# A change to a kernel

A Trainium2 kernel in raw Bass. Each change is traced through the code before it is run; then its result is given, and at the end why.

## The inputs

From the reference program:

~~~python
D_MODEL = 1024
BATCH = 1
SEQ = 256
DEPTH = 1
D_MIX = D_MODEL
GLA_HEADS = 4
GLA_DV = (D_MIX // 2) // GLA_HEADS
GLA_DK = GLA_DV // 2
GLA_LOWRANK = 16
GLA_TAU = 16.0
GLA_CHUNK = 16
ATT_HEADS = 8
ATT_HD = (D_MIX - GLA_HEADS * GLA_DV) // ATT_HEADS
DILATIONS = ((128, 1), (512, 4), (2048, 16))
ATT_BLOCK = 128
N_GROUPS = 4
EXPERTS_PER_GROUP = 8
N_EXPERTS = N_GROUPS * EXPERTS_PER_GROUP
TOP_K = 2
D_FF_EXPERT = 512
MOE_BLOCK = 128
EPS = 1e-6
GLA_QK = GLA_HEADS * GLA_DK
GLA_V = GLA_HEADS * GLA_DV
ATT_W = ATT_HEADS * ATT_HD
IN_SIZES = (GLA_QK, GLA_QK, GLA_V, GLA_V, GLA_LOWRANK, ATT_W, ATT_W, ATT_W)
IN_SPLITS = tuple(sum(IN_SIZES[:i + 1]) for i in range(len(IN_SIZES) - 1))
IN_COLS = sum(IN_SIZES)
CTX_LEN = 256
GRID_W = 64
CHUNK = 64
HG_DK = 128
HG_HEADS = D_MODEL // HG_DK
HG_DV = D_MODEL // HG_HEADS
HG_FDIM = HG_HEADS * HG_DK
HG_VDIM = HG_HEADS * HG_DV
ML_HEADS = 4
ML_DV = D_MODEL // ML_HEADS
ML_DK = ML_DV // 2
ML_QKDIM = ML_HEADS * ML_DK
def setup_inputs(seed=0):
    out = dict(first_inputs(seed))
    for name, value in second_inputs(seed + 1).items():
        if name != "x":
            out[name + "_2"] = value
    return out
def setup_inputs(seed=0):
    import zlib
    import numpy as np
    out = dict(_drawn_inputs(seed))
    spreads = {}
    factors = {'router_group_b': 6.566,
     'router_expert_b': 3.429,
     'ctx_2': 2.771,
     'b_ada_2': 2.693,
     'norm1_g_2': 8.0,
     'norm2_g_2': 11.787,
     'hg_lb_logits_2': 6.852,
     'hg_norm_g_2': 8.0,
     'ml_conv_b_2': 64.0,
     'ml_norm_g_2': 44.694,
     'b_group_2': 20.003,
     'b_router_2': 46.504,
     'final_norm_g_2': 7.995,
     'ml_conv_w_2': 6.702}
    for name, (base, spread) in spreads.items():
        noise = np.random.default_rng([zlib.crc32(name.encode()), seed]).standard_normal(out[name].shape)
        drawn = base * np.exp(spread * noise) if base else spread * noise
        out[name] = jnp.asarray(drawn.astype(out[name].dtype))
    for name, factor in factors.items():
        out[name] = (out[name] * factor).astype(out[name].dtype)
    return out
~~~

## The kernel

This version passes the check below. Parts that the changes do not touch are left out, as marked.

~~~python
from contextlib import ExitStack, contextmanager
import concourse.bass as bass
from concourse import mybir
ALU = mybir.AluOpType
ACT = mybir.ActivationFunctionType
AX_X = mybir.AxisListType.X
F32 = mybir.dt.float32
I32 = mybir.dt.int32
U8 = mybir.dt.uint8
P = 128
D = 1024
T = 256
TT = T // P
KD = D // P
EPS = 1e-6
BANK = 512
LEVELS = (1, 2, 4, 8, 16, 32, 64)
GH, GDK, GDV, GLR = 4, 64, 128, 16
AH, AHD = 8, 64
HH, HDK, HDV = 8, 128, 128
MH, MDK, MDV = 4, 128, 256
# ... lines 22 to 24 left out
FF = 512
# ... lines 26 to 30 left out
        self.sem, self.n = sem, 0
# ... lines 32 to 38 left out
def phase(nc, tag):
    sems = []
    with ExitStack() as st:
        def sb(name, shape, dt=F32):
            return st.enter_context(nc.sbuf_tensor(tag + name, shape, dt))
        def sem(name):
            sems.append(nc.alloc_semaphore(tag + name))
            return sems[-1]
# ... lines 47 to 49 left out
def setup(nc, stack):
    c = Core()
    c.nc = nc
    def sb(name, shape, dt=F32):
        return stack.enter_context(nc.sbuf_tensor(name, shape, dt))
    c.ring = sb("weight_ring", [P, 6, KD * FF])
    c.h = sb("residual", [P, TT, D])
    c.ident = sb("ident", [P, P])
# ... lines 58 to 64 stand in the diff
    c.gain2 = sb("mixer_2_gain", [P, 2, KD])
    c.bias2 = sb("mixer_2_gate_bias", [P, 3, HH])
    c.wg, c.bg = sb("mlstm_gate_w", [P, KD, 16]), sb("mlstm_gate_b", [16, 1])
# ... lines 68 to 70 left out
    c.ps = stack.enter_context(nc.psum_tensor("ps", [P, 8, BANK], F32))
# ... lines 72 to 74 left out
    def arrivals(tag, n):
        return [stack.enter_context(nc.semaphore(f"{tag}{i}")) for i in range(n)]
# ... lines 77 to 84 left out
def both_ways(eng, dst, src, sem):
    nonc = dict(allow_slow_non_contiguous=True)
    eng.dma_start(dst[:, 0, :], by_col(src), **nonc).then_inc(sem, 16)
    eng.dma_start(dst[:, 1, :], src.rearrange("o (p k) -> p (o k)", k=KD), **nonc).then_inc(sem, 16)
def load_small(c, eng, t):
# ... lines 90 to 94 left out
    for i, a in enumerate((O_HQ, O_HF, O_HF + D)):
        eng.dma_start(c.bias2[:, i, :], by_col(b[:, a:a + D]), **nonc).then_inc(c.s_small, 16)
    eng.dma_start(c.bM[:], by_col(b[:, O_MQ:O_MQ + D]), **nonc).then_inc(c.s_small, 16)
# ... lines 98 to 100 left out
    for i, a in enumerate((O_P11, O_P12)):
        eng.dma_start(c.bP[:, i, :], by_col(b[:, a:a + D]), **nonc).then_inc(c.s_small, 16)
def piece(c, slot, n=FF, k=KD):
    return c.ring[:, slot, 0:k * n].rearrange("p (k n) -> p k n", k=k)
def load_one(c, sp, sems, u, which, W, e=None, third=None):
# ... lines 106 to 108 left out
        src = W[2][0, e].rearrange("o (p k) f -> p o (k f)", k=KF)
    else:
        src = W[which][0, e].rearrange("o (p k) f -> p o (k f)", k=KD)
    dst = c.ring[:, slot, :] if u < 2 else third[:, which, :]
# ... lines 113 to 118 left out
def mixer1(c, t, mod):
    nc, ps, h = c.nc, c.ps, c.h
    with phase(nc, "m1_") as (st, sb, sem):
        NLV = len(LEVELS) + 1
# ... lines 123 to 125 left out
        nT = sb("nT", [P, KD, T])
# ... lines 127 to 133 left out
        qT = sb("qT", [P, 2, T])
# ... lines 135 to 137 left out
        az = sb("az", [P, 2, T])
# ... lines 139 to 146 left out
        AT = sb("AT", [P, GH, 4, P])
        cnt = sb("cnt", [P, TT, T])
        add = sb("add", [P, TT, T])
# ... lines 150 to 155 left out
        catG, catA = nT[:, 0:4], nT[:, 4:8]
# ... lines 157 to 159 left out
        pick = sb("mod_pick", [P, 2])
        brow = sb("mod_bias_rows", [NC, P])
        each = sb("mod_each", [NC, NC, 2])
# ... lines 163 to 169 stand in the diff
        junk = Dl[:].rearrange("p x c n -> p (x c n)")
        s_x, s_gain, s_lrw, s_gn = [sem(f"x_in{i}") for i in range(TT)], sem("gain_in"), sem("lowrank_in"), sem("gla_gain_in")
        s_w = [sem(f"w_in{i}") for i in range(6)]
        s_zero, s_ident, s_iota, s_dist, s_AT0 = (sem(x) for x in ("half_made", "ident_made", "iota_made", "dist_made", "AT_zeroed"))
        s_sq, s_stat, s_rstd, s_n = sem("squares"), sem("stat"), sem("rstd"), sem("normed")
        s_tr, s_nTa, s_nTd = sem("transposed"), sem("nT_even"), sem("nT_odd")
        s_proj, s_evac = sem("proj_done"), sem("proj_taken")
        s_az, s_ln = sem("az"), sem("lnz")
        s_D, s_E, s_M = sem("D_ready"), sem("E_ready"), sem("M_ready")
        s_A, s_Atk = sem("A_done"), sem("A_taken")
# ... lines 180 to 199 left out
        for s_, x in zip((3, 4, 0, 1, 2, 5), [WO, WO + 1] + read_order[NX - 6:]):
# ... lines 201 to 209 left out
        def _(sp):
# ... lines 211 to 228 left out
        def _(pool):
# ... lines 230 to 253 left out
        def _(pe):
# ... lines 255 to 261 left out
            def project(j, ks=range(KD)):
# ... lines 263 to 272 left out
                else:
                    if kind == "lr":
                        pe.wait_ge(s_lrw, 48)
                    for k in ks:
                        if j == 0 and k % 2 == 0:
                            pe.wait_ge((s_nTa, s_nTd)[(k // 2) % 2], k // 4 + 1)
                        first, end = k == 0, k == KD - 1
# ... lines 280 to 305 left out
            def weighted_values():
                pe.wait_ge(s_PTe, len(PT_GROUPS))
                pe.wait_ge(s_evac, NJ)
                for hh in range(4):
                    for it in range(TT):
                        for jt in range(it + 1):
                            for par in range(2):
                                a = 2 * hh + par
                                p = PT1[:, a, :] if jt else PT0[:, a, it * P:(it + 1) * P]
                                at = (hh % 2) * T + it * P
# ... lines 316 to 438 left out
        def _(act):
# ... lines 440 to 455 left out
            def take(j):
# ... lines 457 to 459 left out
                if kind == "T":
                    dst = (aqT, akT)[x][:, i, :] if x < 2 else (qT, kT)[i // 2][:, i % 2, :]
                    scale = GDK ** -0.5 if x == 2 and i < 2 else 1.0
                    ins = act.activation(dst, ps[:, bank, 0:T], ACT.Copy, scale=scale)
                elif kind == "N":
                    dst = {3: gr, 4: gv, 5: av}[x][:, i, :]
# ... lines 466 to 480 left out
            def level(l):
                L = 2 ** (l - 1)
# ... lines 483 to 503 left out
            for g, (it, jt, half) in enumerate(PT_GROUPS):
                act.wait_ge(s_PT, g + 1)
                hs = slice(half * 4, half * 4 + 4)
                dst = PT1[:, hs, :] if jt else PT0[:, hs, it * P:(it + 1) * P]
# ... lines 508 to 535 left out
            act.activation(c.modc[:].rearrange("p r k -> p k r"), sums[:, 0:2 * KD, :], ACT.Copy).then_inc(s_modc, 1)
            act.activation(mcol[:], sums[:, 2 * KD:NC, 0], ACT.Copy).then_inc(s_modc, 1)
            for tt in range(TT):
                act.wait_ge(s_ctr, tt + 1)
                act.activation(catG[:, :, tt * P:(tt + 1) * P], ps[:, 2 + tt, :].rearrange("p (k n) -> p k n", k=4), ACT.Copy).then_inc(s_cT, 1)
            act.wait_ge(s_rtr, 1)
            act.activation(mrow[:], ps[0:4 * KD, 0, 0:P], ACT.Copy).then_inc(s_mrow, 1)
# ... lines 543 to 546 left out
        def _(dve):
# ... lines 548 to 552 left out
            dve.tensor_scalar(stat[:, 0, 0:TT], stat[:, 0, 0:TT], 1.0 / D, EPS, ALU.mult, ALU.add).then_inc(s_stat, 1)
# ... lines 554 to 558 left out
            dve.tensor_copy(each[:], c.ident[0:NC, 0:NC][:, :, None].to_broadcast([NC, NC, 2])).then_inc(s_pick, 1)
            dve.wait_ge(s_gain, 16)
            for b in (1, 3):
                dve.wait_ge(s_tr, b + 1)
                for k in (2 * b, 2 * b + 1):
                    ins = dve.tensor_scalar(nT[:, k, :], ps[:, b, (k % 2) * T:(k % 2 + 1) * T], gcol[:, k:k + 1], None, ALU.mult)
                ins.then_inc(s_nTd, 1)
            dve.wait_ge(s_dist, 2)
            for tt in range(TT):
                dd = (dist, part)[tt]
                ct, mt, tmp = cnt[:, tt, :], add[:, tt, :], sq[:, 0:T]
                m4, m16 = sq[:, 512:768].bitcast(I32), sq[:, 768:1024].bitcast(I32)
# ... lines 571 to 574 left out
                link(dve.scalar_tensor_tensor(tmp, m4, 0.0, tmp, ALU.is_equal, ALU.add))
                link(dve.scalar_tensor_tensor(tmp, m16, 0.0, tmp, ALU.is_equal, ALU.add))
                link(dve.tensor_tensor(ct, ct, tmp, ALU.mult))
                link(dve.tensor_scalar(mt, ct, 0.0, -1e30, ALU.is_equal, ALU.mult))
# ... lines 579 to 590 stand in the diff
                                        add[:, 0, 0:P][:, None, :].to_broadcast([P, 4, P]), ALU.add)
            ins.then_inc(s_Stk, 1)
            def take_s1(half):
                dve.wait_ge(s_S, half + 2)
                for par in range(2):
                    a = 4 * half + par
                    ins = dve.tensor_tensor(S1[:, a:a + 3:2, :], ps[:, (2, 0)[half] + par, :].rearrange("p (q n) -> p q n", q=2),
                                            add[:, 1, :][:, None, :].to_broadcast([P, 2, T]), ALU.add)
                ins.then_inc(s_Stk, 1)
            def shift(it):
                s, w = ((S0[:], P), (S1, T))[it]
                link(dve.tensor_reduce(amax[:, it, :], s, AX_X, ALU.max))
                dve.tensor_tensor(s, s, amax[:, it, :][:, :, None].to_broadcast([P, AH, w]), ALU.subtract).then_inc(s_sub, 1)
            def weights(it):
                s, w = ((S0[:], P), (S1, T))[it]
                dve.wait_ge(s_exp, it + 1)
                link(dve.tensor_tensor(s, s, cnt[:, it, 0:w][:, None, :].to_broadcast([P, AH, w]), ALU.mult))
                link(dve.tensor_reduce(den[:, it, :], s, AX_X, ALU.add))
                link(dve.reciprocal(den[:, it, :], den[:, it, :]))
                dve.tensor_tensor(s, s, den[:, it, :][:, :, None].to_broadcast([P, AH, w]), ALU.mult).then_inc(s_P, 1)
# ... lines 611 to 619 left out
            dve.scalar_tensor_tensor(az[:], zT[:], -1.0, zT[:], ALU.mult, ALU.max).then_inc(s_az, 1)
# ... lines 621 to 628 left out
            def differences(l):
                L = 2 ** (l - 1)
# ... lines 631 to 635 left out
            def gather_diag(l):
                dve.wait_ge(s_A, l + 1)
                mask = c.mask_d[:] if l == 0 else c.mask_f[:, min(l, len(LEVELS)) - 1, :]
# ... lines 639 to 647 left out
            for l in range(1, NLV + 1):
                L = 2 ** (l - 1)
# ... lines 650 to 679 left out
def context(c, t, sb, sem, nT, sq, wide):
    ps = c.ps
# ... lines 682 to 703 left out
    for g, (kind, _) in enumerate(groups):
# ... lines 705 to 711 left out
    V = big[:].rearrange("p (t d) -> p t d", t=TT)
    raw = big[0:16, 0:T]
    LI, LF, az = (big[0:MH, (2 * i + 1) * T:(2 * i + 3) * T].rearrange("p (d n) -> p d n", d=2) for i in range(3))
# ... lines 715 to 718 left out
    XW = T + 2
# ... lines 720 to 722 left out
    K = Kc
# ... lines 724 to 740 left out
    s_pad, s_cv, s_sg, s_kc, s_kd = (sem("ctx_" + a) for a in ("padded", "conv", "conv_sig", "keys", "hg_keys"))
# ... lines 742 to 787 left out
    def act_rows(act):
        act.wait_ge(s_gm, 2)
        for b in range(4):
            act.wait_ge(s_xt, b + 1)
            for k in (2 * b, 2 * b + 1):
                ins = act.activation(nT[:, k, :], ps[:, b, (k % 2) * T:(k % 2 + 1) * T], ACT.Identity,
                                     scale=mcol[:, 0, k:k + 1], bias=c.modc[:, 1, k:k + 1])
# ... lines 795 to 819 left out
    def pe_early(pe, i):
        for what, g in early[i]:
            kind, a = groups[g]
            if what == "gate_cols":
                pe.wait_ge(s_ex, 2)
                o = pe_bank(pe, what, g, 6)
                for tile in range(TT):
                    for d in range(2):
                        at = (tile * 2 + d) * MH
                        mm = pe.matmul(o[:, at:at + MH], LF[:, d, tile * P:(tile + 1) * P], c.ident[0:MH, 0:MH], start=True, stop=True)
                mm.then_inc(s_fill[6], 1)
            elif what in ("mk_tr", "hf_tr"):
# ... lines 832 to 837 left out
                for h2 in range(2):
                    for tile in range(TT):
                        at = (h2 * TT + tile) * P
# ... lines 841 to 932 left out
        link = lambda ins: c.vch(dve, ins)
        link(dve.memset(Vm[:, :, MDV:VW], 1.0))
        dve.memset(Xc, 0.0).then_inc(s_pad, 1)
    def dve_step(dve, i):
        link = lambda ins: c.vch(dve, ins)
# ... lines 938 to 983 left out
        if i in at_step and groups[at_step[i]][0] in ("mk", "hf"):
# ... lines 985 to 988 left out
            if kind == "mk":
                for j in range(2):
                    ch = 2 * a + j
                    src, dst = Xc[:, j * XW:j * XW + T + 4], Kc[:, j, :]
# ... lines 993 to 1017 left out
def moe(c, t, w, last):
    nc, ps, h = c.nc, c.ps, c.h
    with phase(nc, w["tag"]) as (st, sb, sem):
# ... lines 1021 to 1030 left out
        nT = sb("nT", [P, KD, T])
# ... lines 1032 to 1054 left out
        gate = sb("gate", [P, 2, TT])
# ... lines 1056 to 1067 left out
        wide = sb("wide", [P, 8, P])
# ... lines 1069 to 1080 left out
        halves = gT[:, 0:2, :].rearrange("p a n -> p (a n)")
# ... lines 1082 to 1085 left out
        s_tr, s_nTa, s_nTd, s_lg, s_lgtk = sem("tr"), sem("nT_even"), sem("nT_odd"), sem("lg_done"), sem("lg_taken")
# ... lines 1087 to 1089 left out
        s_table, s_pad, s_part, s_ptk = sem("block_table"), sem("router_padded"), sem("logit_parts"), sem("parts_taken")
# ... lines 1091 to 1096 left out
        s_silu, s_xg, s_y = sem("silu_done"), sem("x_transposed"), sem("y_taken")
# ... lines 1098 to 1167 left out
        def _(pool):
# ... lines 1169 to 1184 left out
        def _(pe):
# ... lines 1186 to 1232 left out
            def expert(i, q, u):
# ... lines 1234 to 1255 left out
                first, second = known and i == 0, known and i == 1
# ... lines 1257 to 1298 left out
        def _(act):
# ... lines 1300 to 1358 left out
        def _(dve):
# ... lines 1360 to 1532 left out
            dve.tensor_scalar(stat[:, 0, 0:TT], stat[:, 0, 0:TT], 1.0 / D, EPS, ALU.mult, ALU.add).then_inc(s_stat, 1)
# ... lines 1534 to 1536 left out
            for tt in range(TT):
                dst = n[:, tt, :] if last else h[:, tt, :]
                dve.scalar_tensor_tensor(by_m(dst), acc(tt, 0, 4), stat[:, 1, tt:tt + 1], by_m(frow[:]), ALU.mult, ALU.mult).then_inc(s_end, 1)
# ... lines 1540 to 1545 left out
def mixer2(c, t, mod):
    nc, ps, h = c.nc, c.ps, c.h
    with phase(nc, "m2_") as (st, sb, sem):
        NLV = len(LEVELS) + 1
# ... lines 1550 to 1553 left out
        S, C, mctx, lb, oml = c.S, c.C, c.mctx, c.lb, c.oml
        nT = sb("nT", [P, KD, T])
        nTp = sb("nTp", [P, KD, T])
        yaT = sb("yaT", [P, KD, T])
        qT = yaT
        FT = sb("FT", [P, 4128 + 2048])
        Qb = sb("Q", [P, 2 * HH * T])
        Vb = sb("V", [P, TT * D])
        misc = sb("misc", [P, 1536])
        s4, s5 = c.ring[:, 4, :], c.ring[:, 5, :]
        n = Qb[:, 0:2 * D].rearrange("p (t d) -> p t d", t=TT)
        F = FT[:, 0:4096].rearrange("p (d a n) -> p d a n", d=2, a=HH)
# ... lines 1566 to 1573 stand in the diff
        hrow, sqs = misc[:, 0:D], misc[:, D:D + 512]
        X = FT[:, 0:8 * PADW].rearrange("p (a n) -> p a n", a=8)
        QK = FT[:, 2080:4128].rearrange("p (a n) -> p a n", a=8)
        LI, LF, az, MM = (FT[0:MH, 4128 + 512 * i:4128 + 512 * i + 512].rearrange("p (d n) -> p d n", d=2) for i in range(4))
        raw = FT[0:16, 4128 + 1536:4128 + 1536 + T]
# ... lines 1579 to 1582 left out
        gate_m = Qb[:, 0:2 * D].rearrange("p (t n) -> p t n", t=TT)
        y_m = Qb[:, 2 * D:4 * D].rearrange("p (t n) -> p t n", t=TT)
        sel = misc[0:MH, D:D + 512].rearrange("p (a n) -> p a n", a=MH)
        grow_m = misc[:, 0:D]
        den = sb("den_", [P, 1])
        pre = s4.rearrange("p (x a n) -> p x a n", x=2, a=KD)
        A = S[:].rearrange("p d n -> p (d n)").rearrange("p (a n) -> p a n", a=KD)
        ybT = Vb[:].rearrange("p (a n) -> p a n", a=KD)
        yT = FT[:, 0:2048].rearrange("p (a n) -> p a n", a=KD)
        tmp = FT[:, 2080:2592].rearrange("p (b n) -> p b n", b=2)
        g1, hx = FT[:, 2592:3616], FT[:, 3616:4128]
# ... lines 1594 to 1596 left out
        nbT = sb("nbT", [P, 3, HH])
        mark = sb("mark", [P, 1])
        bv = sb("bv", [P, 2, 512])
# ... lines 1600 to 1604 left out
        s_bv, s_bvu, s_hrow, s_grow, s_g1 = [sem(f"bv_in{i}") for i in range(2)], sem("bv_used"), sem("hrow_in"), sem("grow_in"), sem("g1_in")
        s_es, s_eg = sem("expert_scale_in"), sem("expert_gain")
        s_gm, s_stat, s_rstd, s_n, s_tr, s_nT, s_nTp = (sem(a) for a in ("gain", "stat", "rstd", "normed", "n_tr", "nT", "nT_permuted"))
# ... lines 1608 to 1613 stand in the diff
        s_x, s_xtk, s_cv, s_qk, s_v, s_vtk, s_gate = (sem("ml_" + a) for a in ("qk", "qk_taken", "conv", "qk_silu", "tok", "tok_taken", "gate"))
        s_tri, s_kq, s_mbk, s_mx, s_E, s_pt, s_num, s_r, s_cmb = (sem("ml_" + a) for a in (
            "tri", "kq", "M_row", "max_done", "E", "PT", "num", "r", "combined"))
# ... lines 1617 to 1627 stand in the diff
        NF = 24
        def slot_of(p):
            return p % 4
# ... lines 1631 to 1649 left out
        def _(sp):
# ... lines 1651 to 1666 left out
        def _(pool):
            link = lambda ins: c.pch(pool, ins)
            b = t["b_in_2"]
            def bias_row(q):
                a = M2_PIECES[(6, 7, 8, 9, 12, 13, 14, 15)[q]][1]
                pool.dma_start(bv[:, q % 2, :], row_view(b, a, a + 512)).then_inc(s_bv[q % 2], 16)
# ... lines 1673 to 1677 left out
            pool.dma_start(hrow, row_view(t["hg_norm_g_2"], 0, D)).then_inc(s_hrow, 16)
# ... lines 1679 to 1684 left out
                               pattern=[[-1, P]], channel_multiplier=1).then_inc(s_tri, 1)
            pool.wait_ge(s_nT, 8)
            pool.tensor_copy(nTp[:].rearrange("p k (q r) -> p k q r", r=ROWS),
# ... lines 1688 to 1698 stand in the diff
            pool.wait_ge(s_iM, 4)
            pool.memset(X, 0.0).then_inc(s_pad, 1)
            for q in range(4, 6):
                pool.wait_ge(s_bvu, q - 1)
                bias_row(q)
            pool.wait_ge(s_ys, 1)
            pool.tensor_tensor(stat[:, 1, :], stat[:, 0, :], c.neg_half[:], ALU.pow).then_inc(s_yr, 1)
            pool.wait_ge(s_y, 2)
            pool.dma_start(grow_m, row_view(t["ml_norm_g_2"], 0, D)).then_inc(s_grow, 16)
            pool.wait_ge(s_o, 4)
            pool.memset(Vm[:, :, :, MDV:VW], 1.0).then_inc(s_tri, 1)
            both_ways(pool, escale, mod[0:1, 4 * D:5 * D], s_es)
# ... lines 1711 to 1716 left out
            pool.dma_start(g1, row_view(mod, 2 * D, 3 * D)).then_inc(s_g1, 16)
# ... lines 1718 to 1723 left out
        def _(pe):
            pe.wait_ge(s_n, 2)
            for b in range(4):
# ... lines 1727 to 1729 left out
                mm.then_inc(s_tr, 1)
            pe.wait_ge(s_nT, 8)
            for j in range(8):
                w = arrived(pe, j // 4) if j % 4 == 0 else w
                for k in range(KD):
                    mm = pe.matmul(ps[:, (j + 4) % 8, 0:T], w[:, k, (j % 4) * P:(j % 4 + 1) * P], nT[:, k, :], start=(k == 0), stop=(k == KD - 1))
                mm.then_inc(s_q, 1)
            def forget(j):
                w = arrived(pe, 2 + j // 4) if j % 4 == 0 else piece(c, slot_of(2 + j // 4))
                if j < 4:
                    pe.wait_ge(s_qtk, j + 1)
                else:
                    pe.wait_ge(s_ptk, j - 3)
                for k in range(KD):
                    mm = pe.matmul(ps[:, 4 + j % 4, 0:T], w[:, k, (j % 4) * P:(j % 4 + 1) * P], nT[:, k, :], start=(k == 0), stop=(k == KD - 1))
                mm.then_inc(s_p, 1)
# ... lines 1746 to 1791 stand in the diff
                    pe.wait_ge(s_xtk, j - 2)
                for k in range(KD):
                    mm = pe.matmul(ps[:, 1 + j % 3, 0:T], w[:, k, (j % 4) * P:(j % 4 + 1) * P], nTp[:, k, :], start=(k == 0), stop=(k == KD - 1))
                mm.then_inc(s_x, 1)
            pe.wait_ge(s_nTp, 1)
            pe.wait_ge(s_Atk, NU)
# ... lines 1798 to 1802 left out
            pe.wait_ge(s_ttk, 8)
# ... lines 1804 to 1808 left out
            pe.wait_ge(s_iM, 4)
            pe.wait_ge(s_rows, 2)
            for hg in range(2):
                for tile in range(TT):
                    this = slice(tile * P, (tile + 1) * P)
                    for q in range(4):
                        a = hg * 4 + q
                        o = ps[:, 4 + 2 * hg + tile, q * P:(q + 1) * P]
# ... lines 1817 to 1823 stand in the diff
            def values(j):
                i, tile = 12 + j // 2, j % 2
                w = arrived(pe, i) if tile == 0 else piece(c, slot_of(i))
                if j >= 4:
                    pe.wait_ge(s_vtk, j - 3)
                elif j == 1:
# ... lines 1830 to 1845 left out
            for q, src in enumerate((LI, az, LF)):
                for tile in range(TT):
                    for d in range(2):
                        at = ((q * TT + tile) * 2 + d) * MH
# ... lines 1850 to 1879 left out
            for m, (d, a) in enumerate(munits):
# ... lines 1881 to 1883 left out
                for tile in range(TT):
                    this = slice(tile * P, (tile + 1) * P)
# ... lines 1886 to 1891 left out
                    pe.matmul(ps[:, 5 + 2 * (e % 2), 0:VW], QK[:, a, this], C[:, d, a, :], start=True, stop=True).then_inc(s_num, 1)
# ... lines 1893 to 1923 left out
        def _(act):
            act.wait_ge(s_gm, 2)
            for b in range(4):
                act.wait_ge(s_tr, b + 1)
                for k in (2 * b, 2 * b + 1):
# ... lines 1929 to 1934 stand in the diff
            for j in range(2 * HH):
                d, a = divmod(j, HH)
                act.wait_ge(s_p, j + 1)
# ... lines 1938 to 1943 stand in the diff
                act.wait_ge(s_x, j + 1)
                act.activation(X[:, j, 2:2 + T], ps[:, 1 + j % 3, 0:T], ACT.Identity, bias=bM[:, j:j + 1]).then_inc(s_xtk, 1)
            act.wait_ge(s_g, 1)
            act.wait_ge(s_iM, 4)
# ... lines 1948 to 1951 left out
            act.activation(LI, ps[0:MH, 0, :].rearrange("p (d n) -> p d n", d=2), ACT.Copy).then_inc(s_rows, 1)
            act.activation(LF, ps[0:MH, 4, :].rearrange("p (d n) -> p d n", d=2), ACT.Copy).then_inc(s_rows, 1)
# ... lines 1954 to 1956 left out
            c.ach(act, act.activation(az, az, ACT.Exp, scale=-1.0))
            act.activation(az, az, ACT.Ln, bias=1.0).then_inc(s_ln, 1)
# ... lines 1959 to 1961 left out
            for d in range(2):
                act.activation(az[:, d, :], MM[:, d, :], ACT.Exp, scale=-1.0, bias=mctx[:, d, :]).then_inc(s_ex, 1)
            act.activation(LF, LF, ACT.Exp).then_inc(s_ex, 1)
            for b in range(4):
                act.wait_ge(s_ytr, b + 1)
                act.activation(yaT[:, 2 * b:2 * b + 2, :].rearrange("p k n -> p (k n)"), ps[:, 4 + b, :], ACT.Copy).then_inc(s_ya, 1)
            act.wait_ge(s_cv, 8)
            act.activation(QK, QK, ACT.Silu).then_inc(s_qk, 1)
            act.wait_ge(s_vtk, 8)
            act.activation(gate_m, gate_m, ACT.Sigmoid).then_inc(s_gate, 1)
            def exps(m):
                d, a = munits[m]
                act.wait_ge(s_mx, m + 1)
                for jt in range(TT):
                    act.activation(Et[:, m % 2, jt, :], Et[:, m % 2, jt, :], ACT.Exp, scale=-1.0, bias=cols[:, 0, jt, d, a:a + 1]).then_inc(s_E, 1)
            def take_filler(f):
# ... lines 1978 to 1980 left out
                if i < 4:
                    at = 4 * (i // 2) + j
# ... lines 1983 to 1987 left out
            for m, (d, a) in enumerate(munits):
                for tile in range(TT):
# ... lines 1990 to 1993 left out
                    act.activation(r[:, e % 2, :], ps[:, 5 + 2 * (e % 2), 0:VW], ACT.Copy, scale=cols[:, 1, tile, d, a:a + 1]).then_inc(s_r, 1)
# ... lines 1995 to 2002 left out
            for b in (0, 2):
                act.wait_ge(s_ymt, b + 1)
                for x in range(2):
                    act.activation(ybT[:, 2 * b + x, :].rearrange("p (r q) -> p q r", r=ROWS),
                                   ps[:, 4 + b, x * T:(x + 1) * T].rearrange("p (q r) -> p q r", r=ROWS), ACT.Copy).then_inc(s_yb, 1)
        @block.vector
        def _(dve):
            link = lambda ins: c.vch(dve, ins)
            dve.tensor_scalar(stat[:, 0, 0:TT], c.hsq[:], 1.0 / D, EPS, ALU.mult, ALU.add).then_inc(s_stat, 1)
            dve.wait_ge(s_rstd, 1)
# ... lines 2013 to 2064 stand in the diff
                    dve.wait_ge(s_bv[q % 2], 16 * (q // 2) + 16)
# ... lines 2066 to 2113 stand in the diff
                link(dve.tensor_scalar(dst, src[:, 0:T], cw[:, 0, j:j + 1], cb[:, j:j + 1], ALU.mult, ALU.add))
                for w in range(1, CONV_W):
                    ins = dve.scalar_tensor_tensor(dst, src[:, w:w + T], cw[:, w, j:j + 1], dst, ALU.mult, ALU.add)
# ... lines 2117 to 2121 left out
            dve.scalar_tensor_tensor(az, LF, -1.0, LF, ALU.mult, ALU.max).then_inc(s_az, 1)
# ... lines 2123 to 2126 left out
            link(dve.tensor_tensor(LF, LF, az, ALU.subtract))
            one = c.ones[0:MH, 0:1].to_broadcast([MH, T])
# ... lines 2129 to 2138 left out
            for hg in range(2):
                for tile in range(TT):
                    dve.wait_ge(s_o, 2 * hg + tile + 1)
# ... lines 2142 to 2147 left out
            dve.wait_ge(s_silu, 1)
# ... lines 2149 to 2153 left out
            for tile in range(TT):
                yv = y[:, tile, :].rearrange("p (a n) -> p a n", a=HH)
                link(dve.tensor_tensor(yv, yv, stat[:, 1, tile * 8:tile * 8 + 8][:, :, None].to_broadcast([P, HH, HDV]), ALU.mult))
                dve.tensor_tensor(y[:, tile, :], y[:, tile, :], gate[:, tile, :], ALU.mult).then_inc(s_y, 1)
            for a in range(MH):
                link(dve.tensor_copy(sel[:, a, :], c.ident[0:MH, a:a + 1].to_broadcast([MH, P])))
            def values(j):
# ... lines 2161 to 2164 left out
                if j < 4:
                    dst = Vm[:, tile, 2 * q:2 * q + 2, 0:MDV]
                    dve.tensor_tensor(dst, ps[:, j % 4, :].rearrange("p (a n) -> p a n", a=2),
                                      bv[:, q % 2, :].rearrange("p (a n) -> p a n", a=2), ALU.add).then_inc(s_vtk, 1)
                else:
                    dst = gate_m[:, tile, (q - 2) * 512:(q - 2) * 512 + 512]
# ... lines 2171 to 2197 left out
            for m, (d, a) in enumerate(munits):
# ... lines 2199 to 2202 left out
                for tile in range(TT):
                    this = slice(tile * P, (tile + 1) * P)
# ... lines 2205 to 2208 left out
                for tile in range(TT):
# ... lines 2210 to 2215 left out
                    dst = y_m[:, tile, a * MDV:(a + 1) * MDV]
# ... lines 2217 to 2254 left out
            for half in range(2):
                cs = slice(half * 512, half * 512 + 512)
# ... lines 2257 to 2264 left out
def two_blocks(nc, t, mod):
    with ExitStack() as stack:
        c = setup(nc, stack)
        mixer1(c, t, mod)
        with ExitStack() as st:
            c.S = st.enter_context(nc.sbuf_tensor("ctx_S", [P, 2, D], F32))
            c.C = st.enter_context(nc.sbuf_tensor("ctx_C", [P, 2, MH, MDV + 1], F32))
            c.mctx = st.enter_context(nc.sbuf_tensor("ctx_m", [MH, 2, 1], F32))
            c.lb, c.oml = (st.enter_context(nc.sbuf_tensor(n, [P, 2, HH], F32)) for n in ("hg_low", "hg_span"))
# ... lines 2274 to 2298 left out
~~~

## The check

Each version is built for the chip and then run in the instruction-level simulator with its race detector on. The run must end, and the outputs must be finite and agree with the reference within bounds. A version can fail by a data race, a semaphore race, a deadlock, NaN or inf, wrong values, a read of memory that it has not written, or a refusal by the build. The simulator fills memory that was never written with NaN and refuses most reads of bytes that still belong to an earlier tile.

## Change 1, to the kernel above

~~~diff
--- before.py
+++ after.py
@@ -58,7 +58,7 @@
     c.ones = sb("ones", [P, P])
     c.neg_half = sb("neg_half", [P, 16])
     c.mask_f = sb("mask_f", [P, 7, P], U8)
-    c.mask_b = sb("mask_b", [P, 7, P], U8)
+    c.mask_x = sb("mask_x", [P, 7, P], U8)
     c.mask_d = sb("mask_d", [P, P], U8)
     c.modc = sb("modulation_columns", [P, 2, 2 * KD])
     c.hsq = sb("residual_squares", [P, TT])
@@ -163,7 +163,7 @@
         mcol = sb("mod_later_cols", [P, 4 * KD])
         mrow = sb("mod_rows", [4 * KD, P])
         flat = lambda x: x[:].rearrange("p a n -> p (a n)")
-        col, row, xor, lt = (flat(az)[:, i * P:(i + 1) * P].bitcast(I32) for i in range(4))
+        col, row, xor = (flat(az)[:, i * P:(i + 1) * P].bitcast(I32) for i in range(3))
         gt, high = (flat(zT)[:, i * P:(i + 1) * P].bitcast(I32) for i in range(2))
         Mf = M[:].rearrange("p x c n -> p (x c n)")
         dist, part = Mf[:, 0:T].bitcast(I32), Mf[:, T:2 * T].bitcast(I32)
@@ -579,12 +579,11 @@
             dve.wait_ge(s_iota, 3)
             link(dve.tensor_tensor(xor, col, row, ALU.bitwise_xor))
             link(dve.tensor_tensor(gt, col, row, ALU.is_gt))
-            link(dve.tensor_tensor(lt, row, col, ALU.is_gt))
             link(dve.tensor_tensor(c.mask_d[:], col, row, ALU.is_equal))
             for l in range(len(LEVELS)):
                 link(dve.tensor_scalar(high, xor, l, None, ALU.logical_shift_right))
                 link(dve.scalar_tensor_tensor(c.mask_f[:, l, :], high, 1.0, gt, ALU.is_equal, ALU.mult))
-                link(dve.scalar_tensor_tensor(c.mask_b[:, l, :], high, 1.0, lt, ALU.is_equal, ALU.mult))
+                link(dve.tensor_scalar(c.mask_x[:, l, :], high, 1.0, None, ALU.is_equal))
             dve.wait_ge(s_S, 1)
             for par in range(2):
                 ins = dve.tensor_tensor(S0[:, par::2, :], ps[:, par, :].rearrange("p (q n) -> p q n", q=4),
@@ -1566,8 +1565,11 @@
         tot = FT[:, 4128:4128 + 2048]
         K = s4.rearrange("p (d a n) -> p d a n", d=2, a=HH)
         AT = s5.rearrange("p (a q n) -> p a q n", a=HH, q=4)
-        Q = Qb[:].rearrange("p (d a n) -> p d a n", d=2, a=HH)
-        Kd = Q[:, 1]
+        Qm = Qb[:].rearrange("p (d a n) -> p d a n", d=2, a=HH)
+        Q = (Qm[:, 1], Qm[:, 0])
+        Kd = Vb[:].rearrange("p (a n) -> p a n", a=HH)
+        K1 = tot.rearrange("p (a n) -> p a n", a=HH)
+        Km = qT
         V = Vb[:].rearrange("p (t d) -> p t d", t=TT)
         gate = s4[:, 0:2 * D].rearrange("p (t n) -> p t n", t=TT)
         y = s4[:, 2 * D:4 * D].rearrange("p (t n) -> p t n", t=TT)
@@ -1608,6 +1610,7 @@
         s_lbd, s_q, s_qtk, s_p, s_ptk, s_e, s_f, s_kd = (sem(a) for a in (
             "biases_negated", "q_done", "q_taken", "gate_done", "gate_taken", "sigmoid", "gates_scaled", "diag_keys"))
         s_t, s_ttk, s_M, s_A, s_Atk, s_iM, s_o = (sem(a) for a in ("tok_done", "tok_taken", "scaled", "A_done", "A_taken", "inter", "o_done"))
+        s_kr, s_km = sem("keys_scaled"), sem("level_keys")
         s_ys, s_yr, s_silu, s_y, s_ytr, s_ya = (sem(a) for a in ("y_stat", "y_rstd", "hg_gate", "y_ready", "y_tr", "yaT"))
         s_pad, s_g, s_raw, s_mv, s_rows, s_az, s_ln, s_max, s_ex, s_cols, s_ctk = (sem("ml_" + a) for a in (
             "padded", "gates", "raw", "moved", "rows_in", "az", "ln", "max", "exps", "cols", "cols_taken"))
@@ -1617,11 +1620,14 @@
         s_ybd = sem("ml_ybT_odd")
         s_yms, s_ymr, s_ym, s_ymt, s_yb = (sem("ml_" + a) for a in ("y_stat", "y_rstd", "y_ready", "y_tr", "ybT"))
         s_fl, s_flt, s_sg, s_B, s_yt, s_out = (sem("mg_" + a) for a in ("filler", "filler_taken", "sigmoids", "B", "yT", "out"))
-        hunits = [(0, l, hg) for l in range(1, NLV + 1) for hg in range(2)] + [(None, 0, hg) for hg in range(2)] + \
-                 [(1, l, hg) for l in range(1, NLV + 1) for hg in range(2)]
+        DIAG = 0
+        hunits = [(l, hg) for l in (1, DIAG, *range(2, NLV + 1)) for hg in range(2)]
         NU = len(hunits)
-        DIAG = 2 * NLV
-        STEPS = NU // 2
+        def queries_of(l, x, tile):
+            L = 2 ** (l - 1)
+            at = Qm[:, 0, x, tile * P:(tile + 1) * P]
+            runs = [[2 * L, P // (2 * L)], [HH * T + L, 2], [1, L]]
+            return bass.AP(at.tensor, at.offset, [list(at.ap[0])] + [r_ for r_ in runs if r_[1] > 1])
         munits = [(d, a) for a in range(MH) for d in range(2)]
         FILL = (3, 3, 3, 3, 3, 3, 3, 3)
         first_fill = [sum(FILL[:i]) for i in range(9)]
@@ -1688,11 +1694,6 @@
                              nT[:].rearrange("p k (r q) -> p k q r", r=ROWS)).then_inc(s_nTp, 1)
             both_ways(pool, c.egain, t["norm2_g_2"], c.s_gain)
             both_ways(pool, c.eshift, mod[0:1, 3 * D:4 * D], c.s_gain)
-            pool.wait_ge(s_f, 2 * HH)
-            pool.tensor_copy(Kd, K[:, 0]).then_inc(s_kd, 1)
-            pool.wait_ge(s_f, 4 * HH)
-            pool.wait_ge(s_kd, 1)
-            pool.tensor_tensor(Kd, Kd, K[:, 1], ALU.add).then_inc(s_kd, 1)
             for q in range(2, 4):
                 pool.wait_ge(s_bvu, q - 1)
                 bias_row(q)
@@ -1746,46 +1747,45 @@
             def tokens(j):
                 i, tile = 6 + j // 2, j % 2
                 w = arrived(pe, i) if tile == 0 else piece(c, slot_of(i))
-                if j < 4:
-                    pe.wait_ge(s_ptk, 13 + j)
+                if j < 2:
+                    pe.wait_ge(s_ptk, 15 + j)
                 else:
-                    pe.wait_ge(s_ttk, j - 3)
+                    pe.wait_ge(s_ttk, j - 1)
                 for k in range(KD):
-                    mm = pe.matmul(ps[:, 4 + j % 4, :], nT[:, k, tile * P:(tile + 1) * P], w[:, k, :], start=(k == 0), stop=(k == KD - 1))
+                    mm = pe.matmul(ps[:, 6 + j % 2, :], nT[:, k, tile * P:(tile + 1) * P], w[:, k, :], start=(k == 0), stop=(k == KD - 1))
                 mm.then_inc(s_t, 1)
             def unit(m):
-                d, l, hg = hunits[m]
-                if d is None:
-                    pe.wait_ge(s_kd, 2)
+                l, hg = hunits[m]
+                if l == DIAG:
+                    pe.wait_ge(s_kd, 4 * hg + 4)
                 else:
-                    pe.wait_ge(s_M, m + 1 if m < DIAG else m - 1)
-                if m >= 2:
-                    pe.wait_ge(s_Atk, m - 1)
+                    pe.wait_ge(s_M, 2 * (l - 1) + hg + 1)
+                    if l < NLV:
+                        pe.wait_ge(s_km, 12 + 4 * hg if l == 1 else 2 * HH + 2 * (l - 2) + hg + 1)
+                if m >= 3:
+                    pe.wait_ge(s_Atk, m - 2)
                 for q in range(4):
                     x = hg * 4 + q
-                    for tile in range(TT if l < NLV else 1):
-                        o = ps[:, 2 * (m % 2) + tile, q * P:(q + 1) * P]
-                        this, that = slice(tile * P, (tile + 1) * P), slice(P - tile * P, T - tile * P)
-                        if d is None:
+                    for tile in range(TT):
+                        o = ps[:, 2 * (m % 3) + tile, q * P:(q + 1) * P]
+                        this, other = slice(tile * P, (tile + 1) * P), slice(P - tile * P, T - tile * P)
+                        if l == DIAG:
                             a, b = Kd[:, x, this], qT[:, x, this]
                         elif l < NLV:
-                            a, b = K[:, d, x, this], Q[:, d, x, this]
-                        elif d == 0:
-                            a, b = K[:, d, x, this], Q[:, d, x, that]
+                            a, b = (K1 if l == 1 else Km)[:, x, this], queries_of(l, x, tile)
                         else:
-                            a, b = K[:, d, x, that], Q[:, d, x, this]
+                            a, b = K[:, tile, x, this], Q[tile][:, x, other]
                         mm = pe.matmul(o, a, b, start=True, stop=True)
                 mm.then_inc(s_A, 1)
-            for j in range(9):
+            for j in range(2 * HH):
                 forget(j)
             pe.wait_ge(s_qtk, 8)
-            for s_ in range(STEPS):
-                if s_ < 7:
-                    forget(9 + s_)
-                elif s_ < 15:
-                    tokens(s_ - 7)
+            tokens(0)
+            for s_ in range(NU // 2):
                 unit(2 * s_)
                 unit(2 * s_ + 1)
+                if 0 < s_ < NU // 2 - 1:
+                    tokens(s_)
             def qk(j):
                 w = arrived(pe, 10 + j // 4) if j % 4 == 0 else piece(c, slot_of(10 + j // 4))
                 if j >= 3:
@@ -1817,7 +1817,7 @@
                         for jt in range(TT):
                             pe.matmul(o, AT[:, a, jt * 2 + tile, :], V[:, jt, a * P:(a + 1) * P], start=(jt == 0), stop=False)
                         for d in range(2):
-                            mm = pe.matmul(o, Q[:, d, a, this], S[:, d, a * P:(a + 1) * P], start=False, stop=(d == 1))
+                            mm = pe.matmul(o, Q[d][:, a, this], S[:, d, a * P:(a + 1) * P], start=False, stop=(d == 1))
                     mm.then_inc(s_o, 1)
             for j in range(3, 8):
                 qk(j)
@@ -1929,6 +1929,10 @@
                     act.activation(nT[:, k, :], ps[:, b, (k % 2) * T:(k % 2 + 1) * T], ACT.Identity,
                                    scale=mcol[:, 0, k:k + 1], bias=c.modc[:, 0, k:k + 1]).then_inc(s_nT, 1)
             act.wait_ge(s_lbd, 1)
+            def first_keys(j):
+                d, a = divmod(j, HH)
+                act.wait_ge(s_f, 2 * j + 2)
+                act.activation(K1[:, a, d::2], K[:, d, a, d::2], ACT.Copy).then_inc(s_km, 1)
             for j in range(8):
                 act.wait_ge(s_q, j + 1)
                 act.activation(qT[:, j, :], ps[:, (j + 4) % 8, 0:T], ACT.Silu, bias=bT[:, 0, j:j + 1]).then_inc(s_qtk, 1)
@@ -1938,6 +1942,19 @@
                 z = ps[:, 4 + j % 4, 0:T]
                 act.activation(F[:, d, a, :], z, ACT.Sigmoid, bias=bT[:, 1 + d, a:a + 1]).then_inc(s_e, 1)
                 act.activation(K[:, d, a, :], z, ACT.Sigmoid, scale=-1.0, bias=nbT[:, 1 + d, a:a + 1]).then_inc(s_ptk, 1)
+                if j >= 2:
+                    first_keys(j - 2)
+            first_keys(2 * HH - 2)
+            first_keys(2 * HH - 1)
+            act.wait_ge(s_A, 4)
+            for l in range(2, NLV):
+                for hg in range(2):
+                    act.wait_ge(s_kr, 2 * (l - 2) + hg + 1)
+                    hs = slice(hg * 4, hg * 4 + 4)
+                    halves = lambda v: v.rearrange("p c (b s e) -> p (c b) s e", s=2, e=2 ** (l - 1))
+                    for d in range(2):
+                        ins = act.activation(halves(Km[:, hs, :])[:, :, d, :], halves(K[:, d, hs, :])[:, :, d, :], ACT.Copy)
+                    ins.then_inc(s_km, 1)
             act.wait_ge(s_ttk, 8)
             act.activation(gate, gate, ACT.Silu).then_inc(s_silu, 1)
             def take_qk(j):
@@ -2013,52 +2030,59 @@
             for tt in range(TT):
                 dve.tensor_scalar(n[:, tt, :], h[:, tt, :], stat[:, 1, tt:tt + 1], None, ALU.mult).then_inc(s_n, 1)
             dve.tensor_scalar(nbT[:], bT[:], -1.0, None, ALU.mult).then_inc(s_lbd, 1)
-            link(dve.memset(AT, 0.0))
             def forget(j):
                 d, a = divmod(j, HH)
                 dve.wait_ge(s_e, j + 1)
                 dve.wait_ge(s_ptk, j + 1)
                 g, k = F[:, d, a, :], K[:, d, a, :]
                 dve.tensor_scalar(g, g, oml[:, d, a:a + 1], lb[:, d, a:a + 1], ALU.mult, ALU.add).then_inc(s_f, 1)
+                if d == 1:
+                    dve.scalar_tensor_tensor(Kd[:, a, :], k, oml[:, d, a:a + 1], K[:, 0, a, :], ALU.mult, ALU.add).then_inc(s_kd, 1)
                 dve.tensor_scalar(k, k, oml[:, d, a:a + 1], None, ALU.mult).then_inc(s_f, 1)
             def pairs_of(x, l):
                 return x.rearrange("p c (b s e) -> p (c b) s e", s=2, e=2 ** (l - 1))
-            def totals(l):
+            def totals(d, l):
                 m = T // 2 ** (l - 1)
-                return tot[:, HH * (T - 2 * m):HH * (T - m)].rearrange("p (a n) -> p a n", a=HH)
-            def scale(m):
-                d, l, hg = hunits[m]
-                if d is None:
-                    return
-                hs = slice(hg * 4, hg * 4 + 4)
-                if l == 1:
-                    if d:
-                        dve.wait_ge(s_A, DIAG + 2)
-                    dve.wait_ge(s_f, 2 * HH if d == 0 else 4 * HH)
-                    if m == 0:
-                        dve.wait_ge(s_tr, 4)
-                    dve.tensor_tensor(Q[:, d, hs, :], qT[:, hs, :], F[:, d, hs, :], ALU.mult).then_inc(s_M, 1)
-                    return
-                dve.wait_ge(s_A, m - 1)
-                if m == 2:
-                    dve.wait_ge(s_kd, 1)
-                through(d, l - 1, hs, True).then_inc(s_M, 1)
-            def through(d, l, hs, keys):
-                wide = lambda x: x.to_broadcast([P, 4 * T // 2 ** l, 2 ** (l - 1)])
-                below = F[:, d, hs, :] if l == 1 else totals(l)[:, hs, :]
-                ends = below.rearrange("p c (b s) -> p (c b) s", s=2)
-                q, k = pairs_of(Q[:, d, hs, :], l), pairs_of(K[:, d, hs, :], l)
-                if keys:
-                    dve.tensor_tensor(k[:, :, d, :], k[:, :, d, :], wide(ends[:, :, 1 - d:2 - d]), ALU.mult)
-                return dve.tensor_tensor(q[:, :, 1 - d, :], q[:, :, 1 - d, :], wide(ends[:, :, d:d + 1]), ALU.mult)
-            def double(d, l):
-                src = F[:, d] if l == 2 else totals(l - 1)
-                v = src.rearrange("p c (b s) -> p c b s", s=2)
-                link(dve.tensor_tensor(totals(l), v[:, :, :, 0], v[:, :, :, 1], ALU.mult))
-            def inter(d):
-                dve.wait_ge(s_A, DIAG if d == 0 else NU)
+                if l == 2:
+                    v = tot[:, d * HH * m:(d + 1) * HH * m]
+                else:
+                    at = d * HH * T + HH * (T // 2 - 2 * m)
+                    v = FT[:, at:at + HH * m]
+                return v.rearrange("p (a n) -> p a n", a=HH)
+            def ends(d, l, hs):
+                below = F[:, d, hs, :] if l == 1 else totals(d, l)[:, hs, :]
+                return below.rearrange("p c (b s) -> p (c b) s", s=2)
+            wide = lambda x, l: x.to_broadcast([P, 4 * T // 2 ** l, 2 ** (l - 1)])
+            def keys_through(d, l, hs):
+                k = pairs_of(K[:, d, hs, :], l)[:, :, d, :]
+                return dve.tensor_tensor(k, k, wide(ends(d, l, hs)[:, :, 1 - d:2 - d], l), ALU.mult)
+            def queries_through(d, l, hs):
+                q = pairs_of(Q[d][:, hs, :], l)[:, :, 1 - d, :]
+                return dve.tensor_tensor(q, q, wide(ends(d, l, hs)[:, :, d:d + 1], l), ALU.mult)
+            def heads(hg):
+                return slice(hg * 4, hg * 4 + 4)
+            def first(d):
                 for hg in range(2):
-                    through(d, NLV, slice(hg * 4, hg * 4 + 4), False).then_inc(s_iM, 1)
+                    ins = dve.tensor_tensor(Q[d][:, heads(hg), :], qT[:, heads(hg), :], F[:, d, heads(hg), :], ALU.mult)
+                    if d == 1:
+                        ins.then_inc(s_M, 1)
+            def scale(l):
+                for hg in range(2):
+                    dve.wait_ge(s_A, hunits.index((l - 1, hg)) + 1)
+                    keys_through(0, l - 1, heads(hg))
+                    keys_through(1, l - 1, heads(hg)).then_inc(s_kr, 1)
+                    queries_through(0, l - 1, heads(hg))
+                    queries_through(1, l - 1, heads(hg)).then_inc(s_M, 1)
+            def double(l):
+                for d in range(2):
+                    src = F[:, d] if l == 2 else totals(d, l - 1)
+                    v = src.rearrange("p c (b s) -> p c b s", s=2)
+                    link(dve.tensor_tensor(totals(d, l), v[:, :, :, 0], v[:, :, :, 1], ALU.mult))
+            def inter():
+                for hg in range(2):
+                    dve.wait_ge(s_A, NU - 1 + hg)
+                    for d in range(2):
+                        queries_through(d, NLV, heads(hg)).then_inc(s_iM, 1)
             def tokens(j):
                 q, tile = j // 2, j % 2
                 if tile == 0:
@@ -2066,48 +2090,50 @@
                 dve.wait_ge(s_t, j + 1)
                 cs = slice((q % 2) * 512, (q % 2) * 512 + 512)
                 dst = V[:, tile, cs] if j < 4 else gate[:, tile, cs]
-                dve.tensor_tensor(dst, ps[:, 4 + j % 4, :], bv[:, q % 2, :], ALU.add).then_inc(s_ttk, 1)
+                dve.tensor_tensor(dst, ps[:, 6 + j % 2, :], bv[:, q % 2, :], ALU.add).then_inc(s_ttk, 1)
                 if tile == 1:
                     dve.wait_ge(s_ttk, j + 1)
                     dve.tensor_copy(mark[:], c.ones[:, 0:1]).then_inc(s_bvu, 1)
             def gather_A(m):
-                d, l, hg = hunits[m]
+                l, hg = hunits[m]
                 dve.wait_ge(s_A, m + 1)
-                hs = slice(hg * 4, hg * 4 + 4)
-                for tile in range(TT if l < NLV else 1):
-                    src = ps[:, 2 * (m % 2) + tile, :].rearrange("p (a n) -> p a n", a=4)
-                    if d is None:
-                        mask = c.mask_d[:]
-                    elif l < NLV:
-                        mask = (c.mask_f, c.mask_b)[d][:, l - 1, :]
+                for tile in range(TT):
+                    src = ps[:, 2 * (m % 3) + tile, :].rearrange("p (a n) -> p a n", a=4)
+                    mask = c.mask_d[:] if l == DIAG else c.mask_x[:, min(l, NLV - 1) - 1, :]
                     if l == NLV:
-                        ins = dve.tensor_copy(AT[:, hs, 1 + d, :], src)
+                        ins = dve.tensor_copy(AT[:, heads(hg), 1 + tile, :], src)
                     else:
-                        ins = dve.copy_predicated(AT[:, hs, 3 * tile, :], mask[:, None, :].to_broadcast([P, 4, P]), src)
+                        ins = dve.copy_predicated(AT[:, heads(hg), 3 * tile, :], mask[:, None, :].to_broadcast([P, 4, P]), src)
                 ins.then_inc(s_Atk, 1)
-            for j in range(9):
+            for j in range(HH):
                 forget(j)
             dve.wait_ge(s_qtk, 8)
-            for s_ in range(STEPS):
-                d, l, _ = hunits[2 * s_]
-                if d is not None and l >= 3:
-                    double(d, l - 1)
-                scale(2 * s_)
-                if s_:
-                    gather_A(2 * s_ - 1)
-                scale(2 * s_ + 1)
-                gather_A(2 * s_)
-                if s_ < 7:
-                    forget(9 + s_)
-                elif s_ < 15:
-                    tokens(s_ - 7)
-                if s_ == 8:
-                    double(0, NLV)
-                    inter(0)
+            dve.wait_ge(s_f, 2 * HH)
+            dve.wait_ge(s_tr, 4)
+            first(0)
+            for j in range(HH, 2 * HH):
+                forget(j)
+            dve.wait_ge(s_f, 4 * HH)
+            first(1)
+            gather_A(0)
+            scale(2)
+            gather_A(1)
+            double(2)
+            gather_A(2)
+            gather_A(3)
+            tokens(0)
+            double(3)
+            tokens(1)
+            for l in range(3, NLV + 1):
+                scale(l)
+                gather_A(2 * l - 2)
+                gather_A(2 * l - 1)
+                if l < NLV:
+                    double(l + 1)
+                tokens(l - 1)
+            gather_A(NU - 2)
             gather_A(NU - 1)
-            dve.wait_ge(s_A, NU)
-            double(1, NLV)
-            inter(1)
+            inter()
             def conv(j):
                 dve.wait_ge(s_xtk, j + 1)
                 src, dst = X[:, j], QK[:, j, :]
~~~

### Trace

1. Hunks in order.
 - setup: `c.mask_b` becomes `c.mask_x`, same shape.
 - mixer1: `lt` is dropped, and `mask_x` is `high == 1`.
 - mixer2 views: `Q` swaps halves of `Qb`; `Kd` moves to `Vb`, `K1` to `tot`, `Km` to `qT`.
 - Semaphores `s_kr` and `s_km` are added.
 - `hunits` now carries both directions together, and `queries_of` builds a hand-made AP.
 - Pool: the two `Kd` instructions and their `s_f`/`s_kd` waits go.
 - PE: tokens use banks 6 and 7, units use banks 0 to 5, and forgets all come first.
 - ACT: `first_keys` and the `Km` copies are added.
 - DVE: the memset of `AT` goes; totals, scaling and schedule are rewritten.

2. Masks. Is every element of `AT` written without the memset? Level l has mask `xor >> (l-1) == 1`, l = 1 to 7; these and `mask_d` partition the 128 x 128 square. Slots 0 and 3 are therefore fully covered, and slots 1 and 2 come from `tensor_copy` at level 8. Coverage is complete by `s_Atk` = NU.

3. Count of units. NLV = 8, so the levels are 1, DIAG, 2..8: nine pairs, NU = 18. Level l >= 2 has units 2l and 2l+1. The PE loop runs s_ = 0..8, and `0 < s_ < 8` issues tokens 1..7 after tokens(0): eight. DVE takes tokens 0, 1, then l-1 for l = 3..8, also eight.

4. `queries_of`. The base is `Qm[:, 0]`, which is `Q[1]`; the second run step 2048+L reaches `Q[0]` in the second half. For L = 1 the runs are [2,64],[2049,2], 128 elements; for L = 64 they are [2112,2],[1,64]. The highest index is 2048 + 7*256 + 255 = 4095 of 4096, inside the tensor's row, and the partition dimension is kept first. Keys from d = 0 fill s = 0 and from d = 1 fill s = 1, which matches the xor mask.

5. Banks. Unit m uses 2*(m%3)+tile and waits `s_Atk` m-2 from m = 3, so the gather of m-3 is done. Unit 2 first touches banks 4 and 5, last read by ACT for forgets 12 and 13. Unit 1 waits `s_km` 16, and `first_keys(15)` waits `s_f` 32, which DVE reaches only past `s_ptk` 16. Banks 6 and 7: tokens(0) and (1) wait `s_ptk` 15 and 16, later ones `s_ttk` j-1. Closed.

6. `K1` against `totals(d,2)`, both in `tot`. `double(2)` follows `gather_A(1)`, which waits `s_A` 2, so both level-1 units have read `K1`. `totals(d,3)` lands on `F` at d*2048, 512 wide; `F` was last read by `scale(2)` and `double(2)`, earlier on DVE. Sizes 512, 256, 128, 64, 32, 16 at offsets 0, 512, 768, 896, 960, 992 stay disjoint.

7. `Km` on `qT`. ACT waits `s_A` 4, after the DIAG units 2 and 3 read `qT`; each later level waits `s_kr`, which follows DVE's wait on the previous level's unit. `Kd` on `Vb`: tokens(0), the first write of `V`, comes after `gather_A(3)`, which waits `s_A` 4. Both hold.

8. Counts. `first(1)` gives `s_M` 1 and 2; `scale(l)` gives 2(l-1)+hg+1, as the unit waits. `s_kr` 2(l-2)+hg+1 and `s_km` 16+2(l-2)+hg+1 match. At the middle, `scale(5)` waits `s_A` 9 and 10. At the end, `scale(8)` waits 15 and 16 and releases units 16 and 17. Token waits follow the same order, so no cycle appears.

9. `gate` and `K`. The unchanged line `gate = s4[:, 0:2 * D]...` covers s4 elements 0 to 2047. `K = s4.rearrange("p (d a n) -> p d a n", d=2, a=HH)` puts `K[:, 0]`, eight heads of 256, on exactly those elements. Is `K[:, 0]` dead when tokens 4 to 7 write `gate`? In the old order direction 0 ended before DIAG, and tokens(4) came at step 11, within direction 1, so it was. In the new order both directions run to level 8 together.

10. Run it at l = 5. DVE does `scale(5)`, `gather_A(8)`, `gather_A(9)`, `double(6)`, then `tokens(4)`: q = 2, tile 0, cs 0:512, `dst = V[:, tile, cs] if j < 4 else gate[:, tile, cs]`. That overwrites elements 0 to 511 of s4, which are `K[:, 0, 0:2, :]`. ACT copies `K[:, 0, 0:4]` into `Km` for level 5 after `s_kr` 7. DVE's tokens(4) waits only `s_t` 5 and its bias arrival; tokens(4) on PE follows units 8 and 9, level 4. No `s_km` or `s_A` 11 stands between the ACT read and the DVE write. The order is open: a data race.

11. At the other end, l = 8: `scale(8)` releases units 16 and 17, whose tile-0 matmuls read `K[:, 0, x, 0:P]` directly. Then `tokens(7)` writes gate[:, 1, 512:1024], elements 1536 to 2047, heads 6 and 7. Unit 17 reads those heads after `s_M` 16 and `s_Atk` 15; `tokens(7)` waits `s_t` 8, posted before unit 16 on PE. These too are unordered. The Trainium skill's overview page says engines are independent and unsynchronised access to the same memory is a hazard.

12. Even with lucky timing, `scale(6)` and later multiply gate projections in heads 0 and 1 as though they were keys, and the multiplication also alters `gate` before its Silu. The values would be finite but wrong.

13. Weighing. Most new aliases are closed by `s_A` waits, but `gate` still sits on live `K[:, 0]`. The unordered ACT read against the DVE write at tokens(4) is met during the run, before any output comparison, so a race report is forecast, with wrong values behind it.

Verdict before the run: it fails with a data race (chance of passing: 4 in 100).

### Result

The version failed with a data race.

~~~text
RaceCondition: Single-core race (core 0)
WRITE(weight_ring) without proper synchronization with prior op READ(weight_ring) which is Activation instruction #330, but this WRITE is only synchronized with Activation instructions through #329.
Prior Instruction I-7796 : ACT Activation wait:S[m2_keys_scaled]>=7 out=[dt.float32@m2_yaT_set:[[2048, 128], [32, 32], [1, 16]]] in=[dt.float32@weight_ring_set+16384:[[24576, 128], [32, 32], [1, 16]], 0, 1, 0] func=ActivationFunctionType.Copy 
Current Instruction I-8177 : DVE TensorTensor wait:S[m2_tok_done]>=5 out=[dt.float32@weight_ring_set+16384:[[24576, 128], [1, 512]]] in=[dt.float32@ps_set+3072:[[4096, 128], [1, 512]], dt.float32@m2_bv_set:[[1024, 128], [1, 512]]] op=AluOpType.add  update:S[m2_tok_taken]++1
~~~

## Trying a fix

Step 10 found it: Activation I-7796, waiting `s_kr` 7, reads `K[:, 0]` at weight_ring 16384, and DVE I-8177, waiting `s_t` 5, is `tokens(4)` writing `gate` there. All gate writes must follow the last units, which also covers step 11.

~~~diff
--- before.py
+++ after.py
@@ -1785,6 +1785,8 @@
                 unit(2 * s_)
                 unit(2 * s_ + 1)
-                if 0 < s_ < NU // 2 - 1:
+                if 0 < s_ < 6:
                     tokens(s_)
+            tokens(6)
+            tokens(7)
             def qk(j):
                 w = arrived(pe, 10 + j // 4) if j % 4 == 0 else piece(c, slot_of(10 + j // 4))
@@ -2131,7 +2133,10 @@
                 if l < NLV:
                     double(l + 1)
-                tokens(l - 1)
+                if l < 5:
+                    tokens(l - 1)
             gather_A(NU - 2)
             gather_A(NU - 1)
+            for j in range(4, 8):
+                tokens(j)
             inter()
             def conv(j):
~~~

`gather_A(NU - 1)` waits `s_A` 18, behind every PE read of `K` and, through the `s_km` waits, every ACT copy. PE parks tokens 4 and 5 in banks 6 and 7; tokens 6 and 7 wait `s_ttk` 5 and 6 only after unit 17, so no cycle appears. Piece order is unchanged. The left-out weight loads and a fault hidden later in the run are the remaining risks. Chance of passing: 83 in 100.

The patched version passed the check.

The run confirms that the moved gate writes remove the reported race; the patched version was not run on a chip. It cures the fault. "All gate writes must follow the last units" is stricter than the need. Tokens 4 and 6 write heads 0 to 3, which unit 16 reads last; only tokens 5 and 7, on heads 4 to 7, need unit 17. The need itself lasts only while `gate` stays on `K[:, 0]`: other storage free at that time would do too. The patch gives up DVE's gate additions during levels 5 to 8, and on PE tokens 6 and 7 move behind unit 17.

## Why change 1 failed

A tile aliased onto an operand may be written only after the last read of the operand's bytes that the write covers. In the passing kernel the order gave this: direction 0 was units 0 to 15, and DVE's `gather_A(15)` waited `s_A` 16 before it came to `tokens(4)`.

A chip is harmed: as step 11 says of unsynchronised engines, the hazard is real. By the code, DVE's own `scale(6)` follows `tokens(4)` on any timing, so a wait for the reported ACT read alone would not be a cure (not run).

The trace in hindsight. Steps 9 and 10 decided it. Step 11's second place, tokens(7) against unit 17's direct read of heads 6 and 7, is the same fault further on; the patched version has neither, since `tokens(4)` to `tokens(7)` on DVE follow `gather_A(NU - 1)`. Step 12's wrong values were not run. The pass of the patched version, which keeps the `queries_of`, `K1`, `Km`, `Kd` and totals layouts, supports steps 4 to 7 in the simulator only.

To carry over. When a reordering moves an operand's last read later, as merging two passes does, list every tile aliased onto that operand and check that each write still comes after the new last read of the bytes that it covers.
